# A change to a kernel

A Trainium2 kernel in Tile. Each change is traced through the code before it is run; then its result is given, and at the end why.

## The inputs

From the reference program:

~~~python
D_MODEL = 1024
BATCH = 1
SEQ = 2048
DEPTH = 1
GRID_W = 64
EPS = 1e-6
D_MIX = D_MODEL
NA_HEAD_DIM = 64
NA_WIDTH = D_MIX // 2
NA_HEADS = NA_WIDTH // NA_HEAD_DIM
NA_KH = 8
NA_KW = 16
DN_HEAD_DIM = 128
DN_WIDTH = D_MIX - NA_WIDTH
DN_HEADS = DN_WIDTH // DN_HEAD_DIM
DN_CONV = 5
DN_CHUNK = 64
IN_SIZES = (NA_WIDTH,) * 4 + (DN_WIDTH,) * 4 + (DN_HEADS,) * 4
D_IN = sum(IN_SIZES)
kernel_name = 'hymba_natten_gdn_encoder'
_drawn_inputs = setup_inputs
def setup_inputs(seed: int = 0) -> dict:
    key = jax.random.key(seed)
    ks = jax.random.split(key, 12)
    f32 = jnp.float32
    x = jax.random.normal(ks[0], (BATCH, SEQ, D_MODEL), f32)
    norm_w = 1.0 + 0.02 * jax.random.normal(ks[1], (DEPTH, D_MODEL), f32)
    w_in = jax.random.normal(ks[2], (DEPTH, D_MODEL, D_IN), f32) * D_MODEL ** -0.5
    qk_gain_q = 1.0 + 0.02 * jax.random.normal(ks[3], (DEPTH, NA_HEAD_DIM), f32)
    qk_gain_k = 1.0 + 0.02 * jax.random.normal(ks[4], (DEPTH, NA_HEAD_DIM), f32)
    rpb = 0.02 * jax.random.normal(ks[5], (DEPTH, NA_HEADS, 2 * NA_KH - 1, 2 * NA_KW - 1), f32)
    conv_w = jax.random.normal(ks[6], (DEPTH, DN_CONV, 3 * DN_WIDTH), f32) * DN_CONV ** -0.5
    a_log = jnp.log(jax.random.uniform(ks[7], (DEPTH, 2, DN_HEADS), f32, 1.0, 16.0))
    u = jax.random.uniform(ks[8], (DEPTH, 2, DN_HEADS), f32)
    dt = jnp.exp(u * (jnp.log(0.1) - jnp.log(0.001)) + jnp.log(0.001))
    dt_bias = dt + jnp.log(-jnp.expm1(-dt))
    dn_norm_w = 1.0 + 0.02 * jax.random.normal(ks[9], (DEPTH, DN_HEAD_DIM), f32)
    w_out = jax.random.normal(ks[10], (DEPTH, D_MIX, D_MODEL), f32) * D_MIX ** -0.5
    return {'x': x, 'norm_w': norm_w, 'w_in': w_in, 'qk_gain_q': qk_gain_q, 'qk_gain_k': qk_gain_k,
            'rpb': rpb, 'conv_w': conv_w, 'a_log': a_log, 'dt_bias': dt_bias,
            'dn_norm_w': dn_norm_w, 'w_out': w_out}
def setup_inputs(seed=0):
    import zlib
    import numpy as np
    out = dict(_drawn_inputs(seed))
    spreads = {}
    factors = {'norm_w': 4.299, 'qk_gain_q': 8.0, 'qk_gain_k': 8.0, 'rpb': 121.18, 'dn_norm_w': 20.246}
    for name, (base, spread) in spreads.items():
        noise = np.random.default_rng([zlib.crc32(name.encode()), seed]).standard_normal(out[name].shape)
        drawn = base * np.exp(spread * noise) if base else spread * noise
        out[name] = __import__('jax').numpy.asarray(drawn.astype(out[name].dtype))
    for name, factor in factors.items():
        out[name] = (out[name] * factor).astype(out[name].dtype)
    return out
~~~

## The kernel

This version passes the check below. Parts that the changes do not touch are left out, as marked.

~~~python
import numpy as np
from contextlib import ExitStack
import concourse.bass as bass
import concourse.tile as tile
from concourse import mybir
from concourse.masks import make_identity
F32 = mybir.dt.float32
F32R = mybir.dt.float32r
I32 = mybir.dt.int32
AF = mybir.ActivationFunctionType
ALU = mybir.AluOpType
AX = mybir.AxisListType
PSUM = bass.MemoryType.PSUM
DRAM = bass.MemoryType.DRAM
EPS = 1e-6
SB = 4
LB = 3
NA_S0, NA_S1 = 6, 7
PP = 2
HIA = ('t1',)
NA_D = (0, 1, 2, 3)
TG = (("q", 256), ("q", 256), ("k", 256), ("k", 256), ("v", 256), ("v", 256), ("z", 256), ("z", 256), ("dz", 264), ("g", 264))
TOFF = [sum(n for _, n in TG[:i]) for i in range(len(TG))]
NA_R0 = (0, 4, 12, 20)
NA_NR = (12, 16, 16, 12)
NA_C0 = (0, 8, 24, 40)
NA_NC = (24, 32, 32, 24)
NA_T0 = (0, 24, 24, 56)
NA_TY = (0, 1, 1, 2)
NA_TR = (4, 0, 0)
NA_TM = ((0, 12), (12, 16), (28, 12))
def rsqrt_newton(nc, pool, out, x, tag):
    sh = list(x.shape)
    t = pool.tile(sh, F32, tag=tag + "t", name=tag + "t")
    y = pool.tile(sh, F32, tag=tag + "y", name=tag + "y")
    nc.vector.tensor_scalar(y.bitcast(I32), x.bitcast(I32), 1, None, op0=ALU.logical_shift_right)
    nc.vector.tensor_scalar(y.bitcast(I32), y.bitcast(I32), -1.0, float(0x5F3759DF), op0=ALU.mult, op1=ALU.add)
    for i in range(3):
        nc.vector.tensor_tensor(out=t, in0=y, in1=y, op=ALU.mult)
        nc.vector.scalar_tensor_tensor(t, in0=t, scalar=-0.5, in1=x, op0=ALU.mult, op1=ALU.mult)
        nc.vector.scalar_tensor_tensor(out if i == 2 else y, in0=t, scalar=1.5, in1=y, op0=ALU.add, op1=ALU.mult)
def natural(d):
    return d.rearrange("(g r cg c) n -> g r c cg n", g=4, r=8, cg=4)
class Trunk:
    def __init__(self, tc, io):
        self.tc, self.nc, self.io = tc, tc.nc, io
        self.V, self.A, self.G, self.PE = tc.nc.vector, tc.nc.scalar, tc.nc.gpsimd, tc.nc.tensor
        self.dma, self.put = tc.nc.sync.dma_start, tc.nc.scalar.dma_start
    def pool(self, st, name, bufs, **k):
        k.setdefault("reuse_waits", "tile")
        if k.get("space") is DRAM:
            k.pop("reuse_waits")
        return st.enter_context(self.tc.tile_pool(name=name, bufs=bufs, **k))
    def open_projection(self, st):
        io, dma, V = self.io, self.dma, self.V
        P = lambda *a, **k: self.pool(st, *a, **k)
        self.xp, self.wp, self.ld, self.tp, self.sm = P("p1x", 1), P("p1w", 8), P("p1ld", 2), P("p1t", 2), P("p1s", 2)
        self.acc = P("p1acc", 6 - PP, space=PSUM)
        self.trp = P("p1tr", 2, space=PSUM)
        xp = self.xp
        self.nw = xp.tile([128, 8], F32, name="nw")
        dma(self.nw, io["norm_w"])
        self.gq = xp.tile([128, 2], F32, name="gqk")
        dma(self.gq, io["gains"])
        V.scalar_tensor_tensor(self.gq[:, 0:1], in0=self.gq[:, 0:1], scalar=0.125, in1=self.gq[:, 1:2], op0=ALU.mult, op1=ALU.mult)
        self.dnw = xp.tile([128, 512], F32, name="dnw")
        dma(self.dnw, io["dn_norm"].broadcast_to([128, 512]))
        self.rstd = xp.tile([128, 16], F32, name="rstd")
        self.xss = xp.tile([128, 16], F32, name="xss")
    def open_conv(self, st):
        self.cc = self.pool(st, "p1cc", 1)
        self.cp = self.pool(st, "p1c", 2)
        self.cw = self.cc.tile([128, 12, 5], F32, name="cw")
        self.dma(self.cw, self.io["conv_w"])
        self.tailC = self.cc.tile([128, 12, 4], F32, name="tailC")
        self.tailO = self.cc.tile([128, 12, 126], F32, name="tailO")
    def piece(self, src, j, N, name):
        r = self.ld.tile([128, 2, 264], F32, tag="wr", bufs=4, name=f"wr_{name}{j}")[:, :, :N]
        h = self.wp.tile([128, 2, 264], F32R, tag="wh", name=f"wh_{name}{j}")[:, :, :N]
        l = self.wp.tile([128, 2, 264], F32R, tag="wl", name=f"wl_{name}{j}")[:, :, :N]
        self.dma(r, src[:, 2 * j : 2 * j + 2, :])
        if name[:2] in HIA:
            self.A.activation(h, r, AF.Copy)
        else:
            self.V.tensor_copy(h, r)
        self.G.tensor_tensor(out=l, in0=r, in1=h.bitcast(F32), op=ALU.subtract)
        return [h[:, 0], h[:, 1]], [l[:, 0], l[:, 1]]
    def weights(self, src, N, name):
        wh, wl = [], []
        for j in range(4):
            h, l = self.piece(src, j, N, name)
            wh += h
            wl += l
        return wh, wl
    def load_x(self, half, src, N):
        self.xh, self.xl, wh, wl = [], [], [], []
        for k in range(8):
            if k % 2 == 0:
                h, l = self.piece(src, k // 2, N, f"c{half}0")
                wh += h
                wl += l
            r = self.xpool.tile([128, 1024], F32, tag="xr", name=f"xr{half}_{k}")
            self.dma(r, self.io["xt"][half, :, k, :])
            h = self.xp.tile([128, 1024], F32R, tag=f"xh{k}", name=f"xh{half}{k}")
            l = self.xp.tile([128, 1024], F32R, tag=f"xl{k}", name=f"xl{half}{k}")
            self.A.activation(h, r, AF.Copy, scale=self.nw[:, k : k + 1])
            self.V.scalar_tensor_tensor(l, in0=r, scalar=self.nw[:, k : k + 1], in1=h.bitcast(F32), op0=ALU.mult, op1=ALU.subtract)
            self.xh.append(h)
            self.xl.append(l)
        return wh, wl
    def token_norms(self):
        rstd, xss = self.rstd, self.xss
        self.rrow = []
        for half in range(2):
            hs = slice(half * 8, half * 8 + 8)
            for t in range(half * 8, half * 8 + 8):
                r = self.xpool.tile([128, 1024], F32, tag="xr", name=f"xt{t}")
                self.dma(r, self.io["xq"][t])
                self.A.activation(r, r, AF.Square, accum_out=xss[:, t : t + 1])
            self.V.tensor_scalar(xss[:, hs], xss[:, hs], 1.0 / 1024, EPS, op0=ALU.mult, op1=ALU.add)
            rsqrt_newton(self.nc, self.sm, rstd[:, hs], xss[:, hs], "rs")
            pr = self.trp.tile([128, 512], F32, tag="tr", name=f"prs{half}")
            self.PE.transpose(pr[:8, :128], rstd[:, hs], self.ident)
            rsT = self.sm.tile([8, 128], F32, tag="rsT", bufs=1, name=f"rsT{half}")
            self.V.tensor_copy(rsT, pr[:8, :128])
            rd = self.dram.tile([8, 128], F32, name=f"rstd_d{half}")
            self.put(rd, rsT)
            self.rrow.append(rd)
    def token_row(self, half):
        r = self.cc.tile([128, 2, 4, 128], F32, tag="rrow", name=f"rrow{half}")
        self.put(r.rearrange("p a b c -> p (a b c)"), self.rrow[half].rearrange("(o a) b -> o (a b)", o=1).broadcast_to([128, 1024]))
        return r
    def conv_half(self, half, grps=range(6)):
        PE, V, A, G, dma = self.PE, self.V, self.A, self.G, self.dma
        base = 2 if half == 0 else 4
        c0, nch = (0, 7) if half == 0 else (7, 9)
        n = 1022 if half == 0 else 1026
        for grp in grps:
# ... lines 139 to 148 left out
            def mm(ct, g, k):
                pt = accs[ct, g]
                cs, gs = slice(ct * 128, ct * 128 + 128), slice(g * 512, g * 512 + 512)
                PE.matmul(pt, wh[k][:, cs], xh[k][:, gs], start=(k == 0), stop=False)
                PE.matmul(pt, wh[k][:, cs], xl[k][:, gs], start=False, stop=False)
                PE.matmul(pt, wl[k][:, cs], xh[k][:, gs], start=False, stop=(k == 7))
            new = lambda ct, g: self.acc.tile([128, 512], F32, tag="acc", name=f"pc{half}{grp}{ct}{g}")
# ... lines 156 to 163 left out
            for ct in range(2):
                tl = grp * 2 + ct
                kind, head = tl // 4, tl % 4
                cb = self.cp.tile([128, 1030], F32, tag="cb", name=f"cb{half}{tl}")
# ... lines 168 to 188 left out
                ca = self.cp.tile([128, 1026], F32, tag="ca", bufs=1, name=f"ca{half}{tl}")[:, :n]
# ... lines 190 to 192 left out
                co = self.cp.tile([128, 1152], F32, tag="co", name=f"co{half}{tl}")
# ... lines 194 to 199 left out
                if kind < 2:
                    self.put(self.kq_d[:, head, kind, c0 * 128 : (c0 + nch) * 128], co[:, : nch * 128])
                for c1 in range(0, nch, 4):
                    m = min(4, nch - c1)
                    cc = c0 + c1
                    pt = self.trp.tile([128, 4, 128], F32, tag="tr", name=f"ptr{half}{tl}{c1}")
                    for c in range(m):
                        PE.transpose(pt[:, c, :], co[:, (c1 + c) * 128 : (c1 + c + 1) * 128], self.ident)
                    if kind < 2:
                        ss = self.ssk if kind == 0 else self.ssq
                        jk = self.sm.tile([128, 128], F32, tag="junk", bufs=1, name=f"jk{half}{tl}{c1}")
# ... lines 211 to 214 left out
                    to = self.cp.tile([128, 4, 128], F32, tag="tok", name=f"to{half}{tl}{c1}")
# ... lines 216 to 220 left out
            if grp in (1, 3):
                src = self.ssk if grp == 1 else self.ssq
                cs = slice(c0, c0 + nch)
                e = self.sm.tile([128, 4, 9], F32, tag="e", bufs=1, name=f"e{half}{grp}")[:, :, :nch]
                r = self.sm.tile([128, 4, 9], F32, tag="er", bufs=1, name=f"er{half}{grp}")[:, :, :nch]
# ... lines 226 to 232 left out
    def token_group(self, half, t):
# ... lines 234 to 238 left out
        for g in range(2):
            gg = half * 2 + g
            big = self.tp.tile([128, 4, N], F32, tag="big", bufs=3, name=f"tb{half}{t}{g}")
            if kind in "qk":
                sq = self.tp.tile([128, 4, N], F32, tag="big", bufs=3, name=f"sq{half}{t}{g}")
            for cg in range(4):
                ts_ = slice((g * 4 + cg) * 128, (g * 4 + cg + 1) * 128)
                pt = self.acc.tile([128, 512], F32, tag="acc", name=f"pt{half}{t}{g}{cg}")[:, :N]
# ... lines 247 to 272 left out
                        self.put(natural(self.g_d)[gg][:, :, cg], big[:, cg, 248:264])
            else:
                ssn = self.sm.tile([128, 16], F32, tag="ssn", name=f"ssn{half}{t}{g}")
                cc = self.sm.tile([128, 16], F32, tag="cc", name=f"cc{half}{t}{g}")
                h16 = lambda a: a.rearrange("p a (h n) -> p (a h) n", n=64)
                V.tensor_reduce(out=ssn, in_=h16(sq), axis=AX.X, op=ALU.add)
                V.tensor_scalar(ssn, ssn, 1.0 / 64, EPS, op0=ALU.mult, op1=ALU.add)
                rsqrt_newton(self.nc, self.sm, cc, ssn, "qk")
                G.tensor_tensor(out=h16(big), in0=h16(big), in1=cc.unsqueeze(2).to_broadcast([128, 16, 64]), op=ALU.mult)
                w = 0 if kind == "q" else 1
                for pr in range(2):
                    pt = self.trp.tile([128, 4, 128], F32, tag="tr", name=f"pq{half}{t}{g}{pr}")
                    for cg in range(4):
                        PE.transpose(pt[:, cg, :], big[:, cg, pr * 128 : (pr + 1) * 128], self.ident)
                    hi = self.tp.tile([128, 512], F32R, tag="qhi", name=f"qhi{half}{t}{g}{pr}")
                    lo = self.tp.tile([128, 512], F32R, tag="qlo", name=f"qlo{half}{t}{g}{pr}")
                    if kind == "q":
                        s = pt.rearrange("p a b -> p (a b)")
                        A.activation(hi, s, AF.Copy, scale=self.gq[:, 0:1])
                        V.scalar_tensor_tensor(lo, in0=s, scalar=self.gq[:, 0:1], in1=hi.bitcast(F32), op0=ALU.mult, op1=ALU.subtract)
                    else:
                        s = pt.rearrange("p cg (r c) -> p r cg c", r=8)
                        oh, ol = (a.rearrange("p (r cg c) -> p r cg c", r=8, cg=4) for a in (hi, lo))
                        A.activation(oh, s, AF.Copy)
                        V.tensor_tensor(out=ol, in0=s, in1=oh.bitcast(F32), op=ALU.subtract)
                    rows = slice((t % 2) * 256 + pr * 128, (t % 2) * 256 + pr * 128 + 128)
                    cols = slice(gg * 512, gg * 512 + 512)
                    self.put(self.qk_d[w, 0, rows, cols], hi.bitcast(F32))
                    self.put(self.qk_d[w, 1, rows, cols], lo.bitcast(F32))
    def gate_tables(self, c0, c1):
        V, A, dma, PE, io = self.V, self.A, self.dma, self.PE, self.io
        C = c1 - c0
        W = C * 8
        us = slice(c0 * 8, c1 * 8)
        with ExitStack() as st:
            gp = self.pool(st, f"gp{c0}", 1, side="right")
            N = lambda n: f"{n}{c0}"
            raw = gp.tile([128, C, 2, 2, 4], F32, name=N("graw"))
            dma(raw.rearrange("p c d t h -> p c (d t h)"), self.g_d[c0 * 128 : c1 * 128].rearrange("(c p) n -> p c n", p=128))
            gc = gp.tile([128, 2, 8], F32, name=N("gcon"))
            dma(gc.rearrange("p a b -> p (a b)"), io["gate_c"].broadcast_to([128, 16]))
            tri = gp.tile([128, 4, 128], F32, name=N("tri"))
            dma(tri, io["tri"])
            T = lambda n: gp.tile([128, C, 2, 4], F32, name=N(n))
            flat = lambda t: t.rearrange("p c d h -> p (c d h)")
            al = gp.tile([128, 8], F32, name=N("al"))
            A.activation(al, gc[:, 0], AF.Exp)
            V.tensor_scalar(al, al, -1.0, None, op0=ALU.mult)
            a = T("ga")
            per = lambda t: t.rearrange("p (d h) -> p d h", d=2).unsqueeze(1).to_broadcast([128, C, 2, 4])
            V.tensor_tensor(out=a, in0=raw[:, :, :, 1, :], in1=per(gc[:, 1]), op=ALU.add)
            e, s, s2, p = T("ge"), T("gs"), T("gs2"), T("gpoly")
            V.scalar_tensor_tensor(flat(e), in0=flat(a), scalar=-1.0, in1=flat(a), op0=ALU.mult, op1=ALU.max)
            A.activation(flat(e), flat(e), AF.Exp, scale=-1.0)
            V.tensor_scalar(flat(s), flat(e), 2.0, None, op0=ALU.add)
            V.reciprocal(flat(s), flat(s))
            V.tensor_tensor(out=flat(s), in0=flat(s), in1=flat(e), op=ALU.mult)
            V.tensor_tensor(out=flat(s2), in0=flat(s), in1=flat(s), op=ALU.mult)
            V.tensor_scalar(flat(p), flat(s2), 2.0 / 17, 2.0 / 15, op0=ALU.mult, op1=ALU.add)
            for n in (13, 11, 9, 7, 5, 3, 1):
                V.tensor_tensor(out=flat(p), in0=flat(p), in1=flat(s2), op=ALU.mult)
                V.tensor_scalar(flat(p), flat(p), 2.0 / n, None, op0=ALU.add)
            V.tensor_tensor(out=flat(p), in0=flat(p), in1=flat(s), op=ALU.mult)
            V.scalar_tensor_tensor(flat(a), in0=flat(a), scalar=0.0, in1=flat(p), op0=ALU.max, op1=ALU.add)
            V.tensor_tensor(out=a, in0=a, in1=per(al), op=ALU.mult)
            b = T("gb")
            A.activation(b, raw[:, :, :, 0, :], AF.Exp, scale=-1.0)
            V.tensor_scalar(flat(b), flat(b), 1.0, None, op0=ALU.add)
            V.reciprocal(flat(b), flat(b))
            q4 = lambda t: t.rearrange("p (c d h) -> p c d h", c=C, d=2)
            cst, Gt, dec, eK = (t[:, us] for t in (self.cst, self.Gt, self.dec, self.eK))
            for d in range(2):
                V.scalar_tensor_tensor(q4(cst)[:, :, d], in0=b[:, :, d], scalar=-1.0, in1=self.rk2[:, :, c0:c1].rearrange("p h c -> p c h"), op0=ALU.mult, op1=ALU.mult)
            pg = self.pp.tile([128, 4, 128], F32, tag="pp", name=N("pg"))[:, :, :W]
            for i in range(4):
                PE.matmul(pg[:, i], tri[:, i], flat(a), start=True, stop=True)
            gs4 = gp.tile([128, 4, W], F32, name=N("gs4"))
            V.tensor_copy(gs4, pg)
            lg = self.eG[:, us]
            lk = gp.tile([128, W], F32, name=N("lk"))
            for d in range(2):
                g_ = q4(gs4[:, d])[:, :, d]
                V.tensor_copy(q4(Gt)[:, :, d], g_)
                V.tensor_tensor(out=q4(lg)[:, :, d], in0=g_, in1=q4(gs4[:, 2 + d])[:, :, d], op=ALU.add)
                V.tensor_tensor(out=q4(lk)[:, :, d], in0=q4(gs4[:, 3 - d])[:, :, d], in1=g_, op=ALU.subtract)
            V.tensor_tensor(out=dec, in0=gs4[:, 2], in1=gs4[:, 3], op=ALU.add)
            A.activation(dec, dec, AF.Exp)
            A.activation(lg, lg, AF.Exp)
            A.activation(lk, lk, AF.Exp)
            V.tensor_tensor(out=eK, in0=lk, in1=cst, op=ALU.mult)
            pt = self.pp.tile([128, 128], F32, tag="pp", name=N("pgt"))
            PE.transpose(pt[:W], Gt, self.ident)
            row = gp.tile([128, 128], F32, name=N("grow"))
            V.tensor_copy(row[:W], pt[:W])
            self.put(self.gt_d[us], row[:W])
    def chunk(self, c):
        V, A, G, dma, cp = self.V, self.A, self.G, self.dma, self.pc
        kq = cp.tile([128, 4, 2, 128], F32, tag="kq", bufs=self.pcb, name=f"pkq{c}")
        dma(kq, self.kq_d[:, :, :, c * 128 : c * 128 + 128])
        gb = cp.tile([128, 8, 128], F32, tag="gb", bufs=self.pcb, name=f"pgb{c}")
        dma(gb.rearrange("p a b -> p (a b)"), self.gt_d.rearrange("(c u) n -> c (u n)", u=8)[c : c + 1].broadcast_to([128, 1024]))
        V.tensor_tensor(out=gb, in0=gb, in1=self.Gt[:, c * 8 : c * 8 + 8].unsqueeze(2).to_broadcast([128, 8, 128]), op=ALU.subtract)
        G.affine_select(gb[:, 0:4], gb[:, 0:4], pattern=[[0, 4], [1, 128]], compare_op=ALU.is_ge, fill=-1e30, base=0, channel_multiplier=-1)
        G.affine_select(gb[:, 4:8], gb[:, 4:8], pattern=[[0, 4], [-1, 128]], compare_op=ALU.is_ge, fill=-1e30, base=0, channel_multiplier=1)
        A.activation(gb, gb, AF.Exp)
        ai = [cp.tile([128, 2, 4, 128], F32, tag="ai", name=f"ai{c}{d}") for d in range(2)]
        for h2 in range(2):
            pt = self.pp.tile([128, 2, 256], F32, tag="pp", name=f"pk{c}{h2}")
            for j in range(2):
                h = h2 * 2 + j
                self.PE.matmul(pt[:, j], kq[:, h, 0], kq[:, h].rearrange("p a b -> p (a b)"), start=True, stop=True)
            for j in range(2):
                h = h2 * 2 + j
                for d in range(2):
                    u = c * 8 + d * 4 + h
                    V.scalar_tensor_tensor(ai[d][:, :, h], in0=pt[:, j].rearrange("p (a b) -> p a b", a=2), scalar=self.cst[:, u : u + 1],
                                           in1=gb[:, d * 4 + h].unsqueeze(1).to_broadcast([128, 2, 128]), op0=ALU.mult, op1=ALU.mult)
        for d in range(2):
            self.put(self.ad_d[d, :, c], ai[d][:, 0])
            self.put(self.it_d[d, :, c], ai[d][:, 1])
    def solve(self, c0, c1, k):
        with ExitStack() as st:
            pu = self.pool(st, f"pu{c0}", 1, side="right")
            for d in range(2):
                self.blocks(d, c0, c1, pu, (self.V, self.V) if d == 0 else (self.G, self.V))
        with ExitStack() as st:
            self.pj = self.pool(st, f"pj{c0}", 1, side="right")
            self.jb = 1 if c0 == 0 else 2
            self.wn = [[self.pj.tile([128, 4 * k, 128], F32, name=f"wn{c0}{d}{i}") for i in range(self.jb)] for d in range(2)]
            self.wt = [[self.pj.tile([128, 4 * k, 64], F32, name=f"wt{c0}{d}{i}") for i in range(self.jb)] for d in range(2)]
            for d in range(2):
                for t in self.wn[d] + self.wt[d]:
                    self.G.memset(t, 0.0)
            for i in range(c0, c1, k):
                for d in range(2):
                    a = i if d == 0 else max(c0, c1 + c0 - i - k)
                    self.join(d, a, min(i + k, c1) if d == 0 else c1 + c0 - i)
    def blocks(self, d, c0, c1, pool, eng):
        dma, n = self.dma, 4 * (c1 - c0)
        S = 1 if 4 * n <= 128 else 2
        P = 4 * n // S
        U = pool.tile([P, S, 32, 32], F32, name=f"U{c0}{d}")
        X = pool.tile([P, 1024], F32, name=f"X{c0}{d}")
        place = lambda t, b: t[b // S * n : b // S * n + n, b % S]
        for b in range(4):
            r = slice(32 * b, 32 * b + 32)
            dma(place(U, b), self.ad_d[d, r, c0:c1, :, r].rearrange("j c h i -> (c h) j i"))
        for m in range(30, 0, -1) if d == 0 else range(1, 31):
            js, is_ = (slice(0, m), slice(m + 1, 32)) if d == 0 else (slice(m + 1, 32), slice(0, m))
            nj, ni = js.stop - js.start, is_.stop - is_.start
            for e, o in ((eng[0], slice(0, S)),) if eng[0] is eng[-1] or S == 1 else ((eng[0], slice(0, 1)), (eng[1], slice(1, 2))):
                k = o.stop - o.start
                x = X[:, 512 * o.start :][:, : k * nj * ni].rearrange("p (s a b) -> p s a b", s=k, a=nj)
                e.tensor_tensor(out=x, in0=U[:, o, js, m : m + 1].to_broadcast([P, k, nj, ni]), in1=U[:, o, m : m + 1, is_].to_broadcast([P, k, nj, ni]), op=ALU.mult)
                e.tensor_tensor(out=U[:, o, js, is_], in0=U[:, o, js, is_], in1=x, op=ALU.add)
        self.V.memset(U.rearrange("p s j i -> p s (j i)")[:, :, 0 : 32 * 32 : 33], 1.0)
        T = X.rearrange("p (i j) -> p i j", i=32)
        skip = 3 if d == 0 else 0
        for s in range(S):
            self.V.tensor_copy(T, U[:, s].rearrange("p j i -> p i j"))
            for b in range(s, 4, S):
                if b != skip:
                    self.dma(self.ut_d[d, 32 * b : 32 * b + 32, c0:c1].rearrange("i c h j -> (c h) i j"), T[b // S * n : b // S * n + n])
        for b in range(4):
            self.dma(self.wd_d[d, 32 * b : 32 * b + 32, c0:c1].rearrange("j c h i -> (c h) j i"), place(U, b))
    def join(self, d, c, c1):
        dma, A, PE = self.dma, self.A, self.PE
        n = 4 * (c1 - c)
        W, T = self.wn[d][0][:, :n], self.wt[d][0][:, :n]
        for t in self.wn[d], self.wt[d]:
            t.append(t.pop(0))
        E = self.pj.tile([128, n, 128], F32, tag="e", bufs=self.jb, name=f"e{d}{c}")
        dma(E.rearrange("p (c h) i -> p c h i", h=4), self.ad_d[d, :, c:c1])
        skip = 3 if d == 0 else 0
        r = [slice(32 * b, 32 * b + 32) for b in range(4)]
        for b in range(4):
            dma(W[r[b], :, r[b]], self.wd_d[d, r[b], c:c1].rearrange("j c h i -> j (c h) i"))
            if b != skip:
                dma(T[r[b], :, r[b % 2]], self.ut_d[d, r[b], c:c1].rearrange("j c h i -> j (c h) i"))
        f, s = (0, 1) if d == 0 else (1, 0)
        y1 = self.pj.tile([128, n, 32], F32, tag="y1", name=f"y1{d}{c}")
        new = lambda m, w: self.pp.tile([128, n, w], F32, tag="pp", name=f"p{m}{d}{c}")
        fs = [(2 * b + f, 2 * b + s) for b in range(2)]
        p = new("a", 32)
        for u in range(n):
            for i, o in fs:
                PE.matmul(p[r[o], u], E[r[i], u, r[o]], T[r[i], u, r[i % 2]], start=True, stop=True)
        for i, o in fs:
            A.activation(y1[r[o]], p[r[o]], AF.Copy)
        p = new("b", 32)
        for u in range(n):
            for i, o in fs:
                PE.matmul(p[r[i], u], y1[r[o], u], W[r[o], u, r[o]], start=True, stop=True)
            i, o = fs[f]
            PE.matmul(p[r[o], u], W[r[o], u, r[o]], y1[r[o], u], start=True, stop=True)
        for i, o in fs:
            A.activation(W[r[i], :, r[o]], p[r[i]], AF.Copy)
        i, o = fs[f]
        A.activation(T[r[o], :, r[i % 2]], p[r[o]], AF.Copy)
        y2 = self.pj.tile([128, n, 64], F32, tag="y2", name=f"y2{d}{c}")
        F, S = slice(64 * f, 64 * f + 64), slice(64 * s, 64 * s + 64)
        p = new("c", 64)
        for u in range(n):
            PE.matmul(p[S, u], E[F, u, S], T[F, u], start=True, stop=True)
        A.activation(y2[S], p[S], AF.Copy)
        p = new("d", 64)
        for u in range(n):
            PE.matmul(p[F, u], y2[S, u], W[S, u, S], start=True, stop=True)
        A.activation(W[F, :, S], p[F], AF.Copy)
        dma(self.w_d[d, :, c:c1], W.rearrange("p (c h) i -> p c h i", h=4))
    def open_windows(self, st):
        self.nh = self.pool(st, "nh", 1, side="right")
        self.qa, self.ql, self.k = {}, {}, {}
    def load_queries(self, h, x):
        j, cs, rows = h % 2, slice(1024 * x, 1024 * x + 1024), slice(64 * h, 64 * h + 64)
        if j == 0:
            self.ql[x] = self.nh.tile([128, 1024], F32R, tag=f"ql{x}", name=f"ql{h}{x}")
            self.dma(self.ql[x].bitcast(F32), self.qk_d[0, 1, 64 * h : 64 * h + 128, cs])
        self.qa[x] = self.nh.tile([128, 1024], F32R, tag=f"q{x}", name=f"q{h}{x}")
        self.dma(self.qa[x].bitcast(F32), self.qk_d[0, 0:1, rows, cs].to_broadcast([2, 64, 1024]))
    def load_keys(self, h):
        j, rows = h % 2, slice(64 * h, 64 * h + 64)
        own, other = slice(64 * j, 64 * j + 64), slice(64 - 64 * j, 128 - 64 * j)
        k = self.nh.tile([128, 2048], F32R, tag="k", bufs=2, name=f"k{h}")
        self.dma(k[own].bitcast(F32), self.qk_d[1, 0, rows])
        self.dma(k[other].bitcast(F32), self.qk_d[1, 1, rows])
        self.k[h] = k.rearrange("p (r c) -> p r c", c=64)
    def open_attention(self, st):
        P = lambda *a, **k: self.pool(st, *a, **k)
        self.nt, self.nv, self.ns, nm = P("nt", 1), P("nv", 2), P("ns", 2), P("nm", 1)
        self.psc, self.ppt, self.ppo = P("psc", 2, space=PSUM), P("ppt", 2, space=PSUM), P("ppo", 1, space=PSUM)
        self.mask = self.nt.tile([128, 40], F32, name="namask")
        self.dma(self.mask, self.io["na_mask"])
        self.om = [nm.tile([128, 4, 128], F32, name=f"na_o{g}") for g in range(4)]
        self.z, self.tabs, self.vs = {}, {}, {}
    def load_values(self, h):
        vg = self.v_d.rearrange("(b r c) n -> r c b n", b=8, r=4)
        for cg in range(4):
            n = NA_NC[cg]
            v = self.nv.tile([128, 8, 128], F32, tag=f"v{cg}", name=f"v{h}{cg}")
            for r in range(4):
                self.dma(v[r * n : r * n + n], vg[r, NA_C0[cg] : NA_C0[cg] + n, :, h * 64 : h * 64 + 128])
            self.vs[h // 2, cg] = v
    def load_bias(self, h):
        self.raw = self.nt.tile([128, 16, 80], F32, tag="raw", name=f"rpb{h}")
        self.dma(self.raw, self.io["rpb"][h])
    def bias_table(self, h, ty):
        m0, mr = NA_TM[ty]
        t = self.tabs[ty] = self.nt.tile([128, mr, 80], F32, tag=f"tab{ty}", name=f"tab{h}{ty}")
        eng = self.V if h == 0 else self.G
        eng.tensor_tensor(out=t, in0=self.raw[:, NA_TR[ty] : NA_TR[ty] + mr], in1=self.mask[:, m0 : m0 + mr].unsqueeze(2).to_broadcast([128, mr, 80]), op=ALU.add)
    def feed(self, h, g):
        if g == 0:
            if h == 0:
                self.load_bias(0)
                self.bias_table(0, 0)
                self.bias_table(0, 1)
                self.load_values(0)
            else:
                self.load_queries(h, 1)
            self.bias_table(h, 2)
        elif g == 1 and h % 2 == 1 and h < 7:
            self.load_values(h + 1)
        elif g == 2 and h < 7:
            self.load_queries(h + 1, 0)
            self.load_keys(h + 1)
            self.load_bias(h + 1)
        elif g == 3 and h < 7:
            self.bias_table(h + 1, 0)
            self.bias_table(h + 1, 1)
    def chain(self, key, ins):
        i = ins.ins
        prev = self.chains.get(key)
        if prev is not None:
            self.tc.add_manual_dep(i, prev, mybir.DependencyInfo(mybir.DependencyClass.NoSync, mybir.DependencyReason.DATA), reason="order")
        self.chains[key] = i.name
    def attend(self, between):
        units = [(h, g, pair) for h in range(8) for g in range(4) for pair in range(2)]
        self.chains, self.u = {}, {}
        for i in range(len(units) + NA_D[-1]):
            for m in range(2):
                for st, d in zip((self.scores, self.probs), NA_D):
                    if 0 <= i - d < len(units):
                        st(*units[i - d], m)
            for st, d in zip((self.values, self.gate), NA_D[2:]):
                if 0 <= i - d < len(units):
                    st(*units[i - d])
            between(i)
    def scores(self, h, g, pair, m):
        V, A, PE = self.V, self.A, self.PE
        j = h % 2
        own = slice(64 * j, 64 * j + 64)
        if (pair, m) == (0, 0):
            if g == 0:
                self.kh = self.k.pop(h)
            if j == 0:
                self.z[g] = self.ns.tile([128, 4, 128], F32, tag=f"z{g}", bufs=1, name=f"z{h}{g}")
                self.dma(self.z[g], self.z_d[g * 4 : g * 4 + 4, :, h * 64 : h * 64 + 128].rearrange("q p n -> p q n"))
            self.feed(h, g)
            mn = self.ns.tile([128, 4], F32, tag="mn", bufs=4, name=f"mn{h}{g}")
            sm = self.ns.tile([128, 4], F32, tag="sm", bufs=4, name=f"sm{h}{g}")
            self.u[h, g] = dict(mn=mn, sm=sm, z=self.z[g][:, :, 64 * j : 64 * j + 64], s={}, pts={})
        u = self.u[h, g]
        nr, r0 = NA_NR[g], NA_R0[g]
        cg = 2 * pair + m
        ncl, c0, t0 = NA_NC[cg], NA_C0[cg], NA_T0[cg]
        x, q0 = g // 2, ((g * 4 + cg) % 8) * 128
        N, qs = nr * ncl, slice(q0, q0 + 128)
        ps = self.psc.tile([128, 512], F32, tag="sc", name=f"sc{h}{g}{cg}")[:, :N]
        win = self.kh[:, r0 : r0 + nr, c0 : c0 + ncl]
        self.chain("PE", PE.matmul(ps, self.qa[x][:, qs], win, start=True, stop=False))
        self.chain("PE", PE.matmul(ps, self.ql[x][own, qs], win[own], start=False, stop=True))
        s = self.ns.tile([128, 512], F32, tag="s", bufs=SB, name=f"s{h}{g}{cg}")[:, :N]
        v3 = lambda t: t.rearrange("p (r c) -> p r c", c=ncl)
        self.chain("V", V.tensor_tensor_reduce(out=v3(s), in0=v3(ps), in1=self.tabs[NA_TY[g]][:, :, t0 : t0 + ncl], scale=-1.0, scalar=1e30, op0=ALU.add, op1=ALU.min, accum_out=u["mn"][:, cg : cg + 1]))
        self.chain("A", A.activation(s, s, AF.Exp, bias=u["mn"][:, cg : cg + 1], scale=-1.0, accum_out=u["sm"][:, cg : cg + 1]))
        u["s"][cg] = s
    def probs(self, h, g, pair, m):
        u = self.u[h, g]
        nb, cg = NA_NR[g] // 4, 2 * pair + m
        M = 4 * NA_NC[cg]
        pt = self.ppt.tile([128, 4, 128], F32, tag="pt", name=f"pt{h}{g}{cg}")
        for b in range(nb):
            self.chain("PE", self.PE.transpose(pt[:M, b], u["s"][cg][:, b * M : b * M + M], self.ident))
        t = self.ns.tile([128, 4, 128], F32, tag="pts", bufs=4, name=f"pts{h}{g}{cg}")
        self.chain("A", self.A.activation(t[:M, :nb], pt[:M, :nb], AF.Copy))
        u["pts"][cg] = t
    def values(self, h, g, pair):
        u = self.u[h, g]
        nb, b0 = NA_NR[g] // 4, NA_R0[g] // 4
        if pair == 0:
            u["po"] = self.ppo.tile([128, 2, 128], F32, tag="po", name=f"po{h}{g}")
        for b in range(nb):
            for m in range(2):
                cg = 2 * pair + m
                M = 4 * NA_NC[cg]
                self.chain("PE", self.PE.matmul(u["po"][64 * m : 64 * m + 64, pair], self.vs[h // 2, cg][:M, b0 + b, 64 * (h % 2) : 64 * (h % 2) + 64], u["pts"][cg][:M, b], start=(b == 0), stop=(b == nb - 1)))
        if pair == 1:
            u["ot"] = self.ns.tile([128, 2, 128], F32, tag="ot", name=f"ot{h}{g}")
            self.chain("A", self.A.activation(u["ot"], u["po"], AF.Copy))
    def gate(self, h, g, pair):
        if pair == 0:
            return
        V, u, j = self.V, self.u.pop((h, g)), h % 2
        pr = self.ppt.tile([128, 4, 128], F32, tag="pt", name=f"pr{h}{g}")[:, :2]
        for i in range(2):
            self.chain("PE", self.PE.transpose(pr[:, i], u["ot"][:, i], self.ident))
        pr = pr.rearrange("p a (b n) -> p (a b) n", n=64)
        sm = u["sm"]
        V.reciprocal(sm, sm)
        for cg in range(4):
            self.chain("V", V.scalar_tensor_tensor(self.om[g][:, cg, j * 64 : j * 64 + 64], in0=pr[:, cg], scalar=sm[:, cg : cg + 1], in1=u["z"][:, cg], op0=ALU.mult, op1=ALU.mult))
        if j == 1:
            self.dma(self.na_d[g * 4 : g * 4 + 4, :, (h - 1) * 64 : (h + 1) * 64].rearrange("q p n -> p q n"), self.om[g])
    def open_recurrence(self, st):
        P = lambda *a, **k: self.pool(st, *a, **k)
        self.lp, self.op, self.sp, self.rf = P("rl", LB), P("ro", 16), P("rs", 2), P("rf", 2)
        self.pr = P("rpr", 2, space=PSUM)
        self.po_, self.ptag = self.pr, "r"
        self.Sst = [self.sp.tile([128, 4, 128], F32, tag=f"S{d}", name=f"S{d}i") for d in range(2)]
        for t in self.Sst:
            self.G.memset(t, 0.0)
        self.oacc = {}
    def open_output(self, st):
        P = lambda *a, **k: self.pool(st, *a, **k)
        self.wo, self.fp = P("rwo", 1), P("rf2", 2)
        self.po_, self.ptag = P("rpo", 2, space=PSUM), "o"
        self.pt_, self.py_ = P("rpt", 1, space=PSUM), P("rpy", 3, space=PSUM)
    def load_wout(self):
        self.woh, self.wol = [], []
        for k in range(8):
            r = self.fp.tile([128, 1024], F32, tag="x", name=f"wo{k}")
            self.dma(r, self.io["w_out"][:, k])
            h = self.wo.tile([128, 1024], F32R, name=f"woh{k}")
            l = self.wo.tile([128, 1024], F32R, name=f"wol{k}")
            self.A.activation(h, r, AF.Copy)
            self.G.tensor_tensor(out=l, in0=r, in1=h.bitcast(F32), op=ALU.subtract)
            self.woh.append(h)
            self.wol.append(l)
    def step(self, d, c, first):
# ... lines 653 to 655 left out
        w = lp.tile([128, 4, 128], F32, tag="w", name="w" + n)
        dma(w, self.w_d[d, :, c])
        it = lp.tile([128, 4, 128], F32, tag="it", name="it" + n)
        dma(it, self.it_d[d, :, c])
        kq = lp.tile([128, 4, 2, 128], F32, tag="kq", name="kq" + n)
        dma(kq, self.kq_d[:, :, :, c * 128 : c * 128 + 128])
        kv = lp.tile([128, 2, 4, 128], F32, tag="kv", name="kv" + n)
# ... lines 663 to 667 left out
        pk = self.pr.tile([128, 4, 128], F32, tag="r", name="pk" + n)
        for h in range(4):
            PE.matmul(pk[:, h], kq[:, h, 0], s0[:, h], start=True, stop=True)
        f = self.rf.tile([128, 4, 128], F32, tag="f", name="f" + n)
        for h in range(4):
            V.scalar_tensor_tensor(f[:, h], in0=pk[:, h], scalar=self.eG[:, u0 + h : u0 + h + 1], in1=vt[:, h], op0=ALU.mult, op1=ALU.subtract)
        pz = self.pr.tile([128, 4, 128], F32, tag="r", name="pz" + n)
        for h in range(4):
            PE.matmul(pz[:, h], w[:, h], f[:, h], start=True, stop=True)
        z = self.rf.tile([128, 4, 128], F32, tag="z", name="z" + n)
        A.activation(z, pz, AF.Copy)
        if not last:
            pS = self.pr.tile([128, 4, 128], F32, tag="r", name="pS" + n)
            for h in range(4):
                PE.matmul(pS[:, h], kt[:, h], z[:, h], start=True, stop=True)
            s1 = self.sp.tile([128, 4, 128], F32, tag=f"S{d}", name="S" + n)
# ... lines 684 to 686 left out
        pq = self.po_.tile([128, 4, 128], F32, tag=self.ptag, name="pq" + n)
        pi = self.po_.tile([128, 4, 128], F32, tag=self.ptag, name="pi" + n)
# ... lines 689 to 692 left out
        if first:
            o = self.oacc[c] = self.op.tile([128, 4, 128], F32, tag="oacc", name=f"oacc{c}")
        else:
            o = self.fp.tile([128, 4, 128], F32, tag="oq", name="oq" + n)
# ... lines 697 to 701 left out
    def from_tiles(self, t, d, c):
        g, r = c // 4, (c % 4) * 2
        for j in range(2):
            self.dma(t[64 * j : 64 * j + 64].rearrange("p a b -> p (a b)"), d[g * 4 : g * 4 + 4, (r + j) * 16 : (r + j + 1) * 16, :])
    def finish(self, c):
# ... lines 707 to 709 left out
        sq = fp.tile([128, 4, 128], F32, tag="sq", bufs=1, name=f"sq{c}")
        A.activation(sq, o, AF.Square)
        ss = fp.tile([128, 4], F32, tag="ss", name=f"ss{c}")
# ... lines 713 to 717 left out
        co = fp.tile([128, 4], F32, tag="co", name=f"co{c}")
        rsqrt_newton(self.nc, fp, co, ss, "fn")
        V.tensor_tensor(out=co, in0=co, in1=rq, op=ALU.mult)
        dz = fp.tile([128, 4, 128], F32, tag="dz", name=f"dz{c}")
        self.from_tiles(dz, self.dz_d, c)
        na = fp.tile([128, 4, 128], F32, tag="na", name=f"na{c}")
        self.from_tiles(na, self.na_d, c)
        x = fp.tile([128, 1024], F32, tag="x", name=f"x{c}")
# ... lines 726 to 728 left out
        hi = fp.tile([128, 8, 128], F32R, tag="chi", name=f"chi{c}")
        lo = fp.tile([128, 8, 128], F32R, tag="clo", name=f"clo{c}")
        for j, t in enumerate((na, o)):
            pt = self.pt_.tile([128, 4, 128], F32, tag="t", name=f"ct{c}{j}")
# ... lines 733 to 737 left out
        for n in range(2):
            ns = slice(n * 512, n * 512 + 512)
            py = self.py_.tile([128, 512], F32, tag="y", name=f"py{c}{n}")
# ... lines 741 to 746 left out
    def run(self):
        with ExitStack() as st:
            cst = self.pool(st, "const", 1)
            self.dram = self.pool(st, "dram", 1, space=DRAM)
            self.ident = cst.tile([128, 128], F32, name="ident")
            make_identity(self.nc, self.ident)
            for n in ("ssk", "ssq", "rkinv", "rk2", "rq"):
                setattr(self, n, cst.tile([128, 4, 16], F32, name=n))
            for n in ("cst", "Gt", "dec", "eK", "eG"):
                setattr(self, n, cst.tile([128, 128], F32, name=n))
            D = lambda n, sh: setattr(self, n, self.dram.tile(sh, F32, name=n))
# ... lines 758 to 815 left out
                def between(i):
                    if i in at:
                        s = at[i]
                        self.step(0, s, True)
                        self.step(1, 15 - s, True)
# ... lines 821 to 830 left out
def trunk(tc, io):
    Trunk(tc, io).run()
def host_inputs(x, norm_w, w_in, qk_gain_q, qk_gain_k, rpb, conv_w, a_log, dt_bias, dn_norm_w, w_out):
# ... lines 834 to 841 left out
    W = w_in[0].reshape(8, 128, 4112).transpose(1, 0, 2)
    d["wc"] = np.stack([W[:, :, o : o + 256] for p in (2560, 2048, 3072) for o in (p, p + 256)])
    order = np.concatenate([np.arange(0, 2048), np.arange(3584, 4112)])
    d["wt"] = np.concatenate([W[:, :, order[o : o + n]].reshape(128, 8 * n) for o, (_, n) in zip(TOFF, TG)], axis=1)
    d["conv_w"] = conv_w[0].reshape(5, 3, 4, 128)[:, [1, 0, 2]].transpose(3, 1, 2, 0).reshape(128, 12, 5)
    d["gains"] = np.stack([np.tile(qk_gain_q[0], 2), np.tile(qk_gain_k[0], 2)], axis=1)
    d["dn_norm"] = np.tile(dn_norm_w[0], 4).reshape(1, 512)
# ... lines 849 to 873 left out
def kernel(**inputs):
    import concourse.bacc as bacc
    from concourse.bass_utils import run_bass_kernel_spmd
    arrays = host_inputs(**inputs)
    nc = bacc.Bacc("TRN2", target_bir_lowering=False, num_devices=1)
    io = {n: nc.dram_tensor(f"in_{n}", a.shape, mybir.dt.from_np(a.dtype), kind="ExternalInput").ap() for n, a in arrays.items()}
    io["out"] = nc.dram_tensor("out_y", (2048, 1024), F32, kind="ExternalOutput").ap()
    with tile.TileContext(nc, schedule_with_timeline_sim=True) as tc:
        trunk(tc, io)
    r = run_bass_kernel_spmd(nc, [{f"in_{n}": a for n, a in arrays.items()}], core_ids=[0])
    return r.results[0]["out_y"].reshape(1, 2048, 1024)
~~~

## The check

Each version is built for the chip and then run in the instruction-level simulator with its race detector on. The run must end, and the outputs must be finite and agree with the reference within bounds. A version can fail by a data race, a semaphore race, a deadlock, NaN or inf, wrong values, a read of memory that it has not written, or a refusal by the build. The simulator fills memory that was never written with NaN and refuses most reads of bytes that still belong to an earlier tile. Tile gives a tile its slot at its first write; tiles of one tag take their slots in the order in which the code first writes them, while other ready work may be reordered; a deadlock over slots is found when the kernel is built.

## Change 1, to the kernel above

~~~diff
--- before.py
+++ after.py
@@ -1,5 +1,6 @@
 import numpy as np
 from contextlib import ExitStack
+from itertools import chain
 import concourse.bass as bass
 import concourse.tile as tile
 from concourse import mybir
@@ -404,9 +405,9 @@
                 for t in self.wn[d] + self.wt[d]:
                     self.G.memset(t, 0.0)
             for i in range(c0, c1, k):
-                for d in range(2):
-                    a = i if d == 0 else max(c0, c1 + c0 - i - k)
-                    self.join(d, a, min(i + k, c1) if d == 0 else c1 + c0 - i)
+                both = self.join(0, i, min(i + k, c1)), self.join(1, max(c0, c1 + c0 - i - k), c1 + c0 - i)
+                for _ in zip(*both) if self.jb == 2 else chain(*both):
+                    pass
     def blocks(self, d, c0, c1, pool, eng):
         dma, n = self.dma, 4 * (c1 - c0)
         S = 1 if 4 * n <= 128 else 2
@@ -450,7 +451,8 @@
             if b != skip:
                 dma(T[r[b], :, r[b % 2]], self.ut_d[d, r[b], c:c1].rearrange("j c h i -> j (c h) i"))
         f, s = (0, 1) if d == 0 else (1, 0)
-        y1 = self.pj.tile([128, n, 32], F32, tag="y1", name=f"y1{d}{c}")
+        yield
+        y1 = self.pj.tile([128, n, 32], F32, tag="y1", bufs=self.jb, name=f"y1{d}{c}")
         new = lambda m, w: self.pp.tile([128, n, w], F32, tag="pp", name=f"p{m}{d}{c}")
         fs = [(2 * b + f, 2 * b + s) for b in range(2)]
         p = new("a", 32)
@@ -459,6 +461,7 @@
                 PE.matmul(p[r[o], u], E[r[i], u, r[o]], T[r[i], u, r[i % 2]], start=True, stop=True)
         for i, o in fs:
             A.activation(y1[r[o]], p[r[o]], AF.Copy)
+        yield
         p = new("b", 32)
         for u in range(n):
             for i, o in fs:
@@ -469,17 +472,20 @@
             A.activation(W[r[i], :, r[o]], p[r[i]], AF.Copy)
         i, o = fs[f]
         A.activation(T[r[o], :, r[i % 2]], p[r[o]], AF.Copy)
-        y2 = self.pj.tile([128, n, 64], F32, tag="y2", name=f"y2{d}{c}")
+        y2 = self.pj.tile([128, n, 64], F32, tag="y2", bufs=self.jb, name=f"y2{d}{c}")
         F, S = slice(64 * f, 64 * f + 64), slice(64 * s, 64 * s + 64)
+        yield
         p = new("c", 64)
         for u in range(n):
             PE.matmul(p[S, u], E[F, u, S], T[F, u], start=True, stop=True)
         A.activation(y2[S], p[S], AF.Copy)
+        yield
         p = new("d", 64)
         for u in range(n):
             PE.matmul(p[F, u], y2[S, u], W[S, u, S], start=True, stop=True)
         A.activation(W[F, :, S], p[F], AF.Copy)
         dma(self.w_d[d, :, c:c1], W.rearrange("p (c h) i -> p c h i", h=4))
+        yield
     def open_windows(self, st):
         self.nh = self.pool(st, "nh", 1, side="right")
         self.qa, self.ql, self.k = {}, {}, {}
~~~

### Trace

1. Hunks in order.
 - Import hunk: adds the module name `chain` from itertools.
 - `solve` hunk: replaces the inner `for d in range(2)` with two generator objects, drained by `zip` when `self.jb == 2` and by `chain` otherwise.
 - `join` hunk a: a `yield` after the loads; tag "y1" in pool `pj` gets `bufs=self.jb`.
 - `join` hunk b: a `yield` after the y1 copies.
 - `join` hunk c: tag "y2" gets `bufs=self.jb`; a `yield` before `p = new("c", 64)`, one after the y2 copy, one after the `w_d` store.
 - Touched: `pj` tags e, y1, y2; the wn/wt tiles; PSUM tag "pp"; DRAM `ad_d`, `wd_d`, `ut_d`, `w_d`. No explicit semaphores, engines or operand shapes change.

2. Name check. Does the new global `chain` collide with the method `def chain(self, key, ins)`? A method name is a class attribute and is reached only as `self.chain`. The bare `chain(*both)` in `solve` finds the module global. `zip` is the builtin. Closed by name lookup.

3. Does every statement of `join` run? `join` is now a generator, so a call alone does nothing. Its printed caller drains it. There are five yields: after loads, after a, before c, after c, and after the store. Under `zip`, trips 1 to 5 advance generator 0 and then generator 1. On trip 6 generator 0 raises StopIteration, and `zip` stops without advancing generator 1. Generator 1 then stands at its fifth yield, which is the last line, after `dma(self.w_d[...])`. Nothing is lost. Without that final yield, generator 1's d stage would have been skipped under `zip`; the closing `yield` settles this. Under `chain` both generators run to exhaustion, 0 and then 1, which is the old order.

4. Arguments. Old: d=0 took `i` and `min(i + k, c1)`; d=1 took `max(c0, c1 + c0 - i - k)` and `c1 + c0 - i`. New: the same expressions. The calls of `solve` are in the left-out lines of `run`. The halves of 7 and 9 chunks suggest an illustration with c0=7, c1=16, k=2.
 - First trip, i=7: (0,7,9) and (1,14,16).
 - Middle trip, i=11: (0,11,13) and (1,10,12).
 - Last trip, i=15: (0,15,16) and (1,7,8), since 23-15-2=6 is raised to 7.
 Nothing differs from before. Each generator has its own local d, c, n, f, s, r, fs, W, T and E, and `new` closes over that generator's n, d and c. Nothing leaks between directions.

5. Rotation of wn and wt. `W, T = self.wn[d][0][:, :n], self.wt[d][0][:, :n]` and `t.append(t.pop(0))` both precede the first yield and use only index d. Could direction 1 take direction 0's tile while it is live? The lists are separate by d, so the answer is no. On the next i the other of that direction's two tiles is used, and two trips later the first returns. By then its `w_d` store has been traced, so the new load carries a write-after-read dependency on it. The zero blocks come from the memsets before the loop, and the blocks written per tile are unchanged.

6. Tag "e" with two lives. E0 and E1 are both loaded in trip 1 and last read by the c matmul `PE.matmul(p[S, u], E[F, u, S], T[F, u], ...)` in trip 4. Does anything need a third slot? With jb=2, `bufs=self.jb` gives two. The next i's E0 load is traced after both c stages, so its slot wait points backwards in the code. With jb=1 the `chain` branch finishes E0 before it loads E1. Closed by the condition `if self.jb == 2`.

7. Tag "y1". The first write is `A.activation(y1[r[o]], p[r[o]], AF.Copy)` in trip 2; the last read is the b matmuls in trip 3. The order is write y1_0, write y1_1, read y1_0, read y1_1. With one slot, y1_1's first write would wait on b matmuls that come later in the code. Two slots are given exactly when the generators interleave. On the next i, y1_0' needs y1_0, last read earlier. Closed by `tag="y1", bufs=self.jb`.

8. Tag "y2". `tile()` is called in trip 3, but the slot is taken at the first write, in trip 4: y2_0, then y2_1. The reads are in trip 5. Two are live, two slots exist. The serial branch has one live and one slot. `jb` is set before the generators run and stays constant while this `pj` is open. Closed.

9. PSUM tag "pp". The first-write order becomes a0, a1, b0, b1, c0, c1, d0, d1. The pool's bufs is left out. Is any p held across a yield? a0 is filled and copied by A before the yield after a. b0 is filled and copied to W and T before the next one. c0 is copied to y2 before its yield, and d0 to W before the last. No PSUM tile is live at a yield, so even one slot would give only backward waits. With two slots, b0 waits for the release of one of the a tiles, whose copies are already in the code.

10. PSUM conflicts. The Trainium skill's PSUM page says TensorE and another engine on one bank and quadrant collide, and that row tiles may not write one bank together unsynchronised. Direction 1's matmuls can now run beside A's copies of direction 0, but the two p tiles live at once are separate tiles padded to separate banks. Reuse of a bank waits on the A copies. Inside one tile the matmul list is not altered; for `a`, d=0, row tiles 0 and 2 write the distinct quadrants 1 and 3, and each product has `start=True, stop=True`, so no accumulation crosses a yield. `start` clears bits only, and no later matmul adds to those columns.

11. Data order inside one direction: b reads y1 and W diagonals; c reads E, T and the T block copied in b; d reads y2 and W. The code order within each generator is unchanged, and Tile derives the cross-engine waits from accesses. `w_d[d, :, c:c1]` and the loads are indexed by d, so the directions do not meet in DRAM.

12. Space. A bank holds 2048 bytes, and `new(m, 64)` needs 256·n, so n=8 and k=2 at most if one tile is one bank. The growth at jb=2 is then one more y1 (8·32·4 = 1024 bytes) and one more y2 (8·64·4 = 2048 bytes), 3 KiB in all, and zero at jb=1. The pools open around `solve` are left out, so the total cannot be formed.

13. Lifetimes. Both generators are drained inside `with ExitStack() as st`, so `pj` is open for every `self.pj.tile`. Any further caller of `join` in left-out lines cannot be judged.

14. Weighing. No printed line shows a race, a cycle or a lost stage. The riskiest new access is y1_1's write while y1_0 awaits b; it closes at `bufs=self.jb` together with `if self.jb == 2`. The residual doubt is the 3 KiB against an unseen total. The forecast is that the version passes.

Verdict before the run: it passes the check (chance of passing: 88 in 100).

### Result

The version passed the check.

## Why change 1 passed

A near version deadlocked:

~~~text
DeadlockException: Deadlock detected!
Tile e15_2197 (needed by I-2198, InstDMACopy from kernel.py::445) is waiting for a slot of tag 'e' of pool 'pj0' (bufs=1); all of that tag's slots are held by e00_2188.
Tile kq114_11457 (needed by I-11458, InstDMACopy from kernel.py::666) is waiting for a slot of tag 'kq' of pool 'rl' (bufs=3); all of that tag's slots are held by kq00_11004, kq01_11405, kq115_11056.
Tile kv114_11459 (needed by I-11460, InstDMACopy from kernel.py::668) is waiting for a slot of tag 'kv' of pool 'rl' (bufs=3); all of that tag's slots are held by kv00_11006, kv01_11407, kv115_11058.
[cut]
~~~

From that version to this one:

~~~diff
--- before.py
+++ after.py
@@ -1,4 +1,5 @@
 import numpy as np
 from contextlib import ExitStack
+from itertools import chain
 import concourse.bass as bass
 import concourse.tile as tile
@@ -406,5 +407,5 @@
             for i in range(c0, c1, k):
                 both = self.join(0, i, min(i + k, c1)), self.join(1, max(c0, c1 + c0 - i - k), c1 + c0 - i)
-                for _ in zip(*both):
+                for _ in zip(*both) if self.jb == 2 else chain(*both):
                     pass
     def blocks(self, d, c0, c1, pool, eng):
@@ -452,5 +453,5 @@
         f, s = (0, 1) if d == 0 else (1, 0)
         yield
-        y1 = self.pj.tile([128, n, 32], F32, tag="y1", bufs=2, name=f"y1{d}{c}")
+        y1 = self.pj.tile([128, n, 32], F32, tag="y1", bufs=self.jb, name=f"y1{d}{c}")
         new = lambda m, w: self.pp.tile([128, n, w], F32, tag="pp", name=f"p{m}{d}{c}")
         fs = [(2 * b + f, 2 * b + s) for b in range(2)]
@@ -472,5 +473,5 @@
         i, o = fs[f]
         A.activation(T[r[o], :, r[i % 2]], p[r[o]], AF.Copy)
-        y2 = self.pj.tile([128, n, 64], F32, tag="y2", bufs=2, name=f"y2{d}{c}")
+        y2 = self.pj.tile([128, n, 64], F32, tag="y2", bufs=self.jb, name=f"y2{d}{c}")
         F, S = slice(64 * f, 64 * f + 64), slice(64 * s, 64 * s + 64)
         yield
~~~

The likeliest break is tag "e" of `pj`, whose slots are `bufs=self.jb`. Under `zip`, both directions load E before either runs its c matmul, the last reader of E. That needs two slots. The line that keeps it right is `for _ in zip(*both) if self.jb == 2 else chain(*both):`. Since `self.jb = 1 if c0 == 0 else 2`, the solve with `c0 == 0` traces, in each pass of its loop, direction 0's `join` to its end before direction 1's `join` loads anything.

The near version used bare `zip(*both)`. Its message names pool `pj0` with `bufs=1`: e15 (d=1, c=5) waits while e00 (d=0, c=0) holds the slot.

The likely cycle: e00 is released only after direction 0's c matmuls; their "pp" tile is first written after direction 1's a tile, because tiles of one tag are first written in code order; that a tile needs e15. The slot rule comes from the statement of the check and the message; the message does not print the middle links. The kq and kv waits of pool `rl` are likely downstream.

y1 and y2 already had `bufs=2` in the near version, so they were not the fault. With `bufs=self.jb` they have two slots exactly when interleaved.

On a chip. No chip run of this version is shown, and a pass in the simulator leaves that open.

The trace in hindsight. Step 6 decided it: two E tiles live under `zip`, two slots only at jb=2, serial order otherwise. It gave the condition but not the cycle through "pp".

Step 5 is false as worded: "the other of that direction's two tiles" holds only at jb=2; `for i in range(self.jb)` makes one wn and one wt tile per direction at jb=1, and that tile returns on the very next i. The conclusion survives, since the serial branch stores before the next load.

The recounts of steps 3, 4, 7, 8 and 12 hold: five yields, 1024 plus 2048 bytes. Step 4's 7 and 16 were an illustration, as the calls of `solve` are left out; steps 9 and 12 left the bufs of "pp" and the total space open. The pass settles that the space sufficed.

To carry over. When two serial routines are interleaved as generators, count for each tag the tiles live at every yield against its bufs in every configuration, including the one with a single slot. Then follow the first-write order of any shared tag for a cycle.
